# A change to a kernel

A Trainium2 kernel in Tile for eight cores. Each change is traced through the code before it is run; then its result is given, and at the end why.

## The inputs

From the reference program:

~~~python
D_MODEL = 1024
BATCH = 1
SEQ = 512
DEPTH = 1
N_META = 16
BLOCK_Q = 128
A_HEADS = 8
A_HEAD_DIM = 64
A_WIDTH = A_HEADS * A_HEAD_DIM
IDX_HEADS = 8
IDX_DIM = 64
TOPK_MAX = 256
B_HEADS = 8
B_NOPE = 64
B_ROPE = 32
B_V = 64
B_WIDTH = B_HEADS * B_V
Q_LORA = 256
KV_LORA = 128
ROPE_THETA = 10000.0
REL_BUCKETS = 32
REL_MAX_DIST = 128
D_MIX = A_WIDTH + B_WIDTH
IN_SPLITS = (
    A_WIDTH,
    A_WIDTH,
    A_WIDTH,
    A_WIDTH,
    IDX_HEADS * IDX_DIM,
    IDX_DIM,
    IDX_HEADS,
    Q_LORA,
    KV_LORA,
    B_ROPE,
    B_WIDTH,
)
D_IN = sum(IN_SPLITS)
IN_OFFSETS = tuple(int(v) for v in np.cumsum(IN_SPLITS)[:-1])
ALPHA = (2.0 * DEPTH) ** 0.25
BETA = (8.0 * DEPTH) ** -0.25
LN_EPS = 1e-5
RMS_EPS = 1e-6
NEG = float(np.finfo(np.float32).min)
kernel_name = "hymba_dsa_mla_deepnorm"
_drawn_inputs = setup_float32
def setup_float32(seed: int = 0) -> dict:
    key = jax.random.key(0)
    ks = jax.random.split(key, 16)
    f32 = jnp.float32
    nrm = lambda k, shape: jax.random.normal(k, shape, dtype=f32)
    return {
        "x": nrm(ks[0], (BATCH, SEQ, D_MODEL)),
        "meta_tokens": nrm(ks[1], (N_META, D_MODEL)),
        "ln_emb_g": 1.0 + 0.02 * nrm(ks[2], (D_MODEL,)),
        "ln_emb_b": 0.02 * nrm(ks[3], (D_MODEL,)),
        "w_in": nrm(ks[4], (DEPTH, D_MODEL, D_IN)) * D_MODEL ** -0.5,
        "w_uq": nrm(ks[5], (DEPTH, Q_LORA, B_HEADS * (B_NOPE + B_ROPE))) * Q_LORA ** -0.5,
        "q_norm_g": 1.0 + 0.02 * nrm(ks[6], (DEPTH, Q_LORA)),
        "w_ukv": nrm(ks[7], (DEPTH, KV_LORA, B_HEADS * (B_NOPE + B_V))) * KV_LORA ** -0.5,
        "kv_norm_g": 1.0 + 0.02 * nrm(ks[8], (DEPTH, KV_LORA)),
        "rel_bias": 0.2 * nrm(ks[9], (REL_BUCKETS, A_HEADS)),
        "w_out": nrm(ks[10], (DEPTH, D_MIX, D_MODEL)) * (D_MIX ** -0.5) * BETA,
        "ln_post_g": 1.0 + 0.02 * nrm(ks[11], (DEPTH, D_MODEL)),
        "ln_post_b": 0.02 * nrm(ks[12], (DEPTH, D_MODEL)),
    }
def setup_float32(seed=0):
    import zlib
    import numpy as np
    out = dict(_drawn_inputs(seed))
    spreads = {}
    factors = {'ln_emb_g': 2.732,
     'ln_emb_b': 2.824,
     'q_norm_g': 8.0,
     'kv_norm_g': 8.0,
     'rel_bias': 8.0,
     'ln_post_g': 2.829,
     'ln_post_b': 2.887}
    for name, (base, spread) in spreads.items():
        noise = np.random.default_rng([zlib.crc32(name.encode()), seed]).standard_normal(out[name].shape)
        drawn = base * np.exp(spread * noise) if base else spread * noise
        out[name] = __import__('jax').numpy.asarray(drawn.astype(out[name].dtype))
    for name, factor in factors.items():
        out[name] = (out[name] * factor).astype(out[name].dtype)
    return out
def setup_inputs():
    return {k: jnp.asarray(v).astype(jnp.bfloat16) for k, v in setup_float32(0).items()}
~~~

## The kernel

This version passes the check below.

~~~python
import math
from contextlib import ExitStack
import numpy as np
import ml_dtypes
import concourse.bass as bass
from concourse import mybir
from concourse.replica_groups import get_cc_xor_peer_info
BF = mybir.dt.bfloat16
F16 = mybir.dt.float16
F32 = mybir.dt.float32
ACT = mybir.ActivationFunctionType
OP = mybir.AluOpType
AX = mybir.AxisListType
NEGBIG = -1.0e30
NC8 = 8
NO = 624
ALPHA = 2.0 ** 0.25
SCALE_B = 96.0 ** -0.5
GROUPS = [list(range(8))]
def input_shard_spec():
    return {}
def _bucket(d):
    d = np.maximum(d, 0)
    df = np.maximum(d, 1).astype(np.float32)
    large = 16 + (np.log(df / np.float32(16)) / np.float32(math.log(8.0)) * np.float32(16)).astype(np.int32)
    return np.where(d < 16, d, np.minimum(large, 31))
def _tables():
    c = np.arange(8)
    bk = _bucket(np.arange(2048))
    lim = np.zeros((8, 128, 2), np.float32)
    for a in range(4):
        for k in range(32):
            d = np.nonzero(bk == k)[0]
            lo, hi = (d[0], 4096 if k == 31 else d[-1]) if len(d) else (1, 0)
            lim[:, 32 * a + k, 0] = 496 + 8 * a + c - hi
            lim[:, 32 * a + k, 1] = 496 + 8 * a + c - lo
    half, j = np.divmod(np.arange(128), 64)
    ktl, r, ii = np.meshgrid(np.arange(2), np.arange(8), np.arange(16), indexing="ij")
    idx = (8 * (16 * ktl + ii) + r).reshape(-1)[None] + 256 * half[:, None]
    tiny = -((np.arange(512, dtype=np.uint32) + 0x0D80) << 16).view(np.float32)
    cm = np.where(idx[None] <= (8 * j[:, None])[None] + c[:, None, None], tiny[idx][None], NEGBIG)
    jj = np.arange(128) % 16
    r2, ii2 = np.meshgrid(np.arange(8), np.arange(16), indexing="ij")
    k2 = (8 * ii2 + r2).reshape(-1)
    mb = np.where(k2[None, None] > (8 * jj[:, None])[None] + c[:, None, None], NEGBIG, 0.0)
    inv = (10000.0 ** (-np.arange(0, 32, 2, dtype=np.float32) / np.float32(32))).astype(np.float32)
    rp = np.zeros((8, 128, 144), np.float32)
    for cc in range(8):
        pos = np.concatenate([16 + 8 * np.arange(64) + cc, np.arange(16)]).astype(np.float32)
        ang = (pos[None] * inv[:, None]).astype(np.float32)
        co, si = np.cos(ang), np.sin(ang)
        cos32 = np.concatenate([co, co])
        sin32 = np.concatenate([-si, si])
        rp[cc, :, 64:] = np.concatenate([cos32, cos32, sin32, sin32])
        rp[cc, :, :64] = np.concatenate([cos32, sin32, cos32, sin32])[:, :64] * SCALE_B
    q = np.arange(128) % 64
    i2 = (q[:, None] == np.arange(64)[None]).astype(np.float32)
    ident = np.eye(128, dtype=np.float32)
    rw = np.arange(128)
    sl = (rw[:, None] // 16) % 2 == np.arange(2)[None]
    cid = np.concatenate([i2, ident], axis=1).astype(np.float32)
    mb = np.concatenate([np.broadcast_to(mb, (8, 128, 128)), np.broadcast_to(sl[None], (8, 128, 2))], axis=2).astype(np.float32)
    sw = np.roll(np.eye(128, dtype=np.float32), 64, axis=0)
    p32 = np.arange(128) % 32
    sw = np.concatenate([sw, 0.25 * (p32[:, None] == p32[None])], axis=1).astype(np.float32)
    bf = ml_dtypes.bfloat16
    cm = np.concatenate([cm.astype(np.float32).astype(bf), lim.view(bf)], axis=2)
    rp = np.concatenate([rp, np.ascontiguousarray(mb.astype(bf)).view(np.float32)], axis=2)
    return cm, rp, sw.astype(bf), cid.astype(bf)
def kernel(tc, ins, outs):
    nc = tc.nc
    cm_np, rp_np, sw_np, id_np = _tables()
    d_cm = nc.inline_tensor(cm_np, name="k_cm")
    d_rp = nc.inline_tensor(rp_np, name="k_rp")
    d_id = nc.inline_tensor(id_np, name="k_id")
    d_sw = nc.inline_tensor(sw_np, name="k_sw")
    x, meta = ins["x"], ins["meta_tokens"]
    w_in, w_uq, w_ukv, w_out = ins["w_in"], ins["w_uq"], ins["w_ukv"], ins["w_out"]
    out = outs[0]
    with ExitStack() as es, tc.sbuf_pool(name="sb", bufs=1) as sb, \
         tc.psum_pool(name="pj", bufs=6) as ppj, \
         tc.psum_pool(name="sc", bufs=1) as psc:
        def pj(name):
            return ppj.tile([128, 512], F32, name=name, tag="pj")
        def sc(name):
            return psc.tile([128, 1024], F32, name=name, tag="sc")
        def dep(a, b):
            tc.add_manual_dep(a.ins, b.ins.name, mybir.DependencyInfo(mybir.DependencyClass.Sync, mybir.DependencyReason.DATA), reason="order")
        def warm(n, w=512):
            wscr = pj("wscr")
            for _ in range(n):
                nc.tensor.matmul(wscr[:, 0:w], wz[:, 0:128], wz[:, 0:w], start=True, stop=True)
        mm, tr, act, dve, pool = nc.tensor.matmul, nc.tensor.transpose, nc.scalar, nc.vector, nc.gpsimd
        wI = sb.tile([128, 8, 584], BF, name="wI")
        wIv = w_in[0, :, 2048:2632].rearrange("(c p) n -> p c n", p=128)
        gB = sb.tile([80, 1024], BF, name="gB")
        hx = sb.tile([80, 1024], BF, name="hx")
        cid = sb.tile([128, 192], BF, name="cid")
        brow = sb.tile([1, 1024], BF, name="brow")
        prow = sb.tile([3, 128], BF, name="prow")
        grow = sb.tile([128, 1024], BF, name="grow")
        wz = sb.tile([128, 512], BF, name="wz")
        nc.vector.memset(wz[:], 0.0)
        nc.vector.memset(grow[:], 0.0)
        onesq = sb.tile([128, 80], BF, name="onesq")
        nc.vector.memset(onesq[:], 1.0)
        xv = x[0].rearrange("(j c) d -> c j d", c=8)
        for arm in tc.SwitchCoreId(engines=[mybir.EngineType.SP], n=128):
            nc.sync.dma_start(out=hx[0:64, :], in_=xv[arm.logical % 8])
        nc.sync.dma_start(out=cid[:], in_=d_id[:, :])
        nc.sync.dma_start(out=wI[:, 1:8], in_=wIv[:, 1:8])
        pid = nc.partition_id()
        nc.scalar.dma_start(out=wI[:, 0:1], in_=wIv[:, 0:1])
        nc.scalar.dma_start(out=grow[0:1, :], in_=ins["ln_emb_g"].rearrange("(a b) -> a b", a=1))
        rb = sb.tile([128, 8], BF, name="rb")
        nc.gpsimd.dma_start(out=hx[64:80, :], in_=meta[:, :])
        nc.gpsimd.dma_start(out=brow[:], in_=ins["ln_emb_b"].rearrange("(a b) -> a b", a=1))
        nc.gpsimd.dma_start(out=prow[0:2, :], in_=ins["q_norm_g"][0].rearrange("(a b) -> a b", b=128))
        nc.gpsimd.dma_start(out=prow[2:3, :], in_=ins["kv_norm_g"][0].rearrange("(a b) -> a b", b=128))
        nc.gpsimd.dma_start(out=rb[:], in_=ins["rel_bias"][:, :].unsqueeze(0).to_broadcast([4, 32, 8]))
        eps = sb.tile([128, 2], F32, name="eps")
        nc.vector.memset(eps[:, 0:1], 1e-5)
        nc.vector.memset(eps[:, 1:2], 1e-5 / ALPHA ** 2)
        epsw = sb.tile([128, 1], F32, name="epsw")
        nc.scalar.activation(epsw[:], eps[:, 0:1], ACT.Abs_reciprocal_sqrt)
        i2, ident = cid[:, 0:64], cid[:, 64:192]
        wfull = w_in[0].rearrange("(c p) n -> p c n", p=128)
        cmt = sb.tile([128, 260], BF, name="cmt")
        cm, lim = cmt[:, 0:256], cmt[:, 256:260].bitcast(F32)
        nc.sync.dma_start(out=cmt[:], in_=d_cm[bass.ds(pid, 1)].rearrange("c p f -> (c p) f"))
        wC = sb.tile([128, 8, 416], BF, name="wC")
        nc.sync.dma_start(out=wC[:, 0:5], in_=wfull[:, 0:5, 2632:3048])
        oh = sb.tile([128, NO], BF, name="oh")
        def wslice(dst, base, c0=0, c1=8):
            return nc.sync.dma_start(out=dst, in_=wfull[:, c0:c1, base:base + 512].rearrange("p c (h n) -> p c h n", h=8)[:, :, bass.ds(pid, 1), :].rearrange("p c h n -> p c (h n)"))
        late1, lateb, late2, wod = [], [], [], []
        rp = sb.tile([128, 209], F32, name="rp")
        rpq, rpk = rp[:, 0:64], rp[:, 64:144]
        wuq = sb.tile([128, 2, 768], BF, name="wuq")
        wKQ = sb.tile([128, 8, 128], BF, name="wKQ")
        wVa = sb.tile([128, 8, 64], BF, name="wVa")
        wG = sb.tile([128, 8, 128], BF, name="wG")
        wukv = sb.tile([128, 1024], BF, name="wukv")
        mbt = rp[:, 144:209].bitcast(BF)
        mb = mbt[:, 0:128]
        mk = sb.tile([128, 64], BF, name="mk")
        sl = sb.tile([128, 128], BF, name="sl")
        latec = nc.sync.dma_start(out=wC[:, 5:8], in_=wfull[:, 5:8, 2632:3048])
        for c0 in (0, 4):
            late1.append(wslice(wKQ[:, c0:c0 + 4, 0:64], 512, c0, c0 + 4))
            late1.append(wslice(wKQ[:, c0:c0 + 4, 64:128], 0, c0, c0 + 4))
        late1.append(nc.sync.dma_start(out=rp[:], in_=d_rp[bass.ds(pid, 1)].rearrange("c p f -> (c p) f")))
        late1.append(nc.sync.dma_start(out=wuq[:], in_=w_uq[0].rearrange("(c p) n -> p c n", p=128)))
        late1.append(nc.sync.dma_start(out=wukv[:], in_=w_ukv[0]))
        late1.append(wslice(wVa[:], 1024))
        swb = sb.tile([128, 256], BF, name="swb")
        late1.append(nc.sync.dma_start(out=swb[:], in_=d_sw[:, :]))
        lateb.append(wslice(wG[:, :, 0:64], 1536))
        lateb.append(wslice(wG[:, :, 64:128], 3048))
        swp = sb.tile([128, 256], F32, name="swp")
        selg = sb.tile([128, 1024], BF, name="selg")
        wown = sb.tile([128, 1024], BF, name="wown")
        late2.append(nc.sync.dma_start(out=wown[:], in_=w_out[0].rearrange("(k p) n -> k p n", p=128)[bass.ds(pid, 1)].rearrange("k p n -> (k p) n")))
        wO = sb.tile([128, 8, 4, 258], BF, name="wO")
        for k, a0, a1 in [(k, 0, 4) for k in (4, 5, 6, 7)] + [(0, 0, 2), (0, 2, 4)] + [(k, 0, 4) for k in (1, 2, 3)]:
            wod.append(nc.sync.dma_start(out=wO[:, k, a0:a1, 0:256], in_=w_out[0, 128 * k:128 * k + 128].rearrange("p (a d) -> p a d", a=4)[:, a0:a1]))
        lng = sb.tile([128, 2, 256], BF, name="lng")
        for k, nm_ in enumerate(("ln_post_g", "ln_post_b")):
            wod.append(nc.sync.dma_start(out=lng[:, k, :], in_=ins[nm_][0].rearrange("(a d) -> a d", a=4).unsqueeze(1).to_broadcast([4, 32, 256])))
        ones = sb.tile([1, 80], BF, name="ones")
        nc.vector.memset(ones[:], 1.0)
        epsv = sb.tile([128, 4], F32, name="epsv")
        nc.vector.memset(epsv[:, 2:3], -1.0)
        nc.vector.memset(epsv[:, 0:1], -0.5)
        nc.vector.memset(epsv[0:64, 1:2], 1.0)
        nc.vector.memset(epsv[64:128, 1:2], 0.125)
        kig = sb.tile([128, 8, 64], F16, name="kig")
        hTg = sb.tile([128, 8, 8, 64], F16, name="hTg")
        kag = sb.tile([128, 9, 528], F16, name="kag")
        qag = sb.tile([64, 8, 64], F16, name="qag")
        gA = sb.tile([128, 9, 64], F16, name="gA")
        gG = sb.tile([128, 9, 64], F16, name="gG")
        vng = sb.tile([128, 8, 4, 64], F16, name="vng")
        vmg = sb.tile([128, 8, 64], F16, name="vmg")
        kbg = sb.tile([128, 8, 2, 64], F16, name="kbg")
        czg = sb.tile([128, 4, 128], F16, name="czg")
        yg = [sb.tile([128, 8, 256], BF, name="yg0"), sb.tile([128, 8, 256], BF, name="yg1")]
        nc.vector.memset(vmg[:], 0.0)
        wsm = sb.tile([128, 8, 2], F32, name="wsm")
        cc = es.enter_context(tc.collective(replica_groups=GROUPS, sems=10, shared_outs=[
            kig[:], hTg[:], kag[:], qag[:], gA[:], gG[:], vng[:], vmg[64:80], kbg[:], czg[:], wsm[:], yg[0][:], yg[1][:]]))
        s_ki, s_h, s_ka, s_va, s_kb, s_g, s_gA, s_qa, *s_y = cc.sems
        def send(sem, dst, src, inc=0, **kw):
            return inc + cc.remote_dma_broadcast_einops(dst, src, remote_sem=sem, **kw)
        ET = mybir.EngineType
        order = es.enter_context(ExitStack())
        order.enter_context(tc.manual_schedule(engines={ET.PE, ET.DVE, ET.Activation, ET.Pool}))
        rbx = sb.tile([128, 528], BF, name="rbx")
        pool.memset(rbx[:], 0.0)
        PMA = sb.tile([128, 8, 64], F16, name="PMA")
        PMB = sb.tile([128, 8, 64], F16, name="PMB")
        qaz = sb.tile([128, 4, 4, 2, 16], F16, name="qaz")
        pool.memset(qaz[:], 0.0)
        id16 = sb.tile([128, 128], F16, name="id16")
        st = sb.tile([80, 2, 6], F32, name="st")
        mv = sb.tile([80, 2], F32, name="mv")
        rstd = sb.tile([80, 2], F32, name="rstd")
        xg = sb.tile([80, 1024], F16, name="xg")
        pgb = [pj("pgb0"), pj("pgb1")]
        warm(6)
        for i in range(2):
            mm(pgb[i][0:80, :], onesq[:], grow[:, 512 * i:512 * i + 512], start=True, stop=True)
        pzs = [pj("pz0"), pj("pz1")]
        pzv = [p_[:, 0:320].rearrange("p (c n) -> p c n", c=4) for p_ in pzs]
        for c in range(8):
            mm(pzv[c // 4][:, c % 4, :], brow[0:1, 128 * c:128 * c + 128], ones[:], start=(c % 4 == 0), stop=False, skip_group_check=True)
        warm(2)
        act.copy(gB[:, 0:512], pgb[0][0:80, :])
        for i in range(2):
            dve.bn_stats(st[:, i, :], hx[:, 512 * i:512 * i + 512])
        pool.memset(PMB[:], 0.0)
        pool.memset(PMA[:], 0.0)
        nio = sb.tile([128, NO], F32, name="nio")
        pool.iota(nio[:], [[1, NO]], base=0, channel_multiplier=0, allow_small_or_imprecise_dtypes=True)
        avg = sb.tile([128, 1], F16, name="avg")
        pool.memset(avg[:], 1.0 / 1024)
        Pall = sb.tile([128, 8, 64 + 528], F16, name="Pall")
        pool.memset(Pall[:, :, 0:64], 0.0)
        dve.tensor_copy(id16[:], ident)
        dve.bn_aggr(mv[:], st[:])
        dve.tensor_tensor(xg[:, 0:512], hx[:, 0:512], gB[:, 0:512], OP.mult)
        act.activation(rstd[:, 0:1], mv[:, 1:2], ACT.Abs_reciprocal_sqrt, bias=eps[0:80, 0:1])
        act.copy(gB[:, 512:1024], pgb[1][0:80, :])
        d1 = sb.tile([80, 80], F16, name="d1")
        d2 = sb.tile([80, 80], F16, name="d2")
        dve.tensor_scalar(d1[:], id16[0:80, 0:80], rstd[:, 0:1], None, OP.mult)
        dve.tensor_scalar(d2[:], d1[:], mv[:, 0:1], -1.0, OP.mult, OP.mult)
        dve.tensor_tensor(xg[:, 512:1024], hx[:, 512:1024], gB[:, 512:1024], OP.mult)
        hT = sb.tile([128, 8, 64], F16, name="hT")
        hmx = sb.tile([128, 8, 80], F16, name="hmx")
        for i in range(2):
            for k in range(4):
                c = 4 * i + k
                cs = slice(128 * c, 128 * c + 128)
                mm(pzv[i][:, k, :], xg[:, cs], d1[:], start=False, stop=False, skip_group_check=True)
            for k in range(4):
                c = 4 * i + k
                cs = slice(128 * c, 128 * c + 128)
                mm(pzv[i][:, k, :], gB[:, cs], d2[:], start=False, stop=True, skip_group_check=True)
            cs = slice(4 * i, 4 * i + 4)
            if i == 0:
                act.copy(hT[:, cs], pzv[i][:, :, 0:64])
                act.copy(hmx[:, cs, 64:80], pzv[i][:, :, 64:80])
            else:
                dve.tensor_copy(hT[:, cs], pzv[i][:, :, 0:64])
                hev = dve.tensor_copy(hmx[:, cs, 64:80], pzv[i][:, :, 64:80])
        pk = pj("pk")
        for c in range(8):
            for s0 in (0, 64):
                pkl = mm(pk[s0:s0 + 64, 0:64], wI[:, c, 512:576], hT[:, c, :], start=(c == 0), stop=(c == 7))
            if c == 2:
                dep(latec, pkl)
        ki = sb.tile([128, 64], F16, name="ki")
        kev = dve.tensor_scalar(ki[:], pk[:, 0:64], 0.125, None, OP.mult)
        inc = send(s_ki, kig[:], ki[:], repeat="R p f -> S p R f")
        cc.wait_inc(s_ki, inc, acquire=[kig[:]])
        pool.tensor_copy(hmx[:, :, 0:64], hT[:])
        hTs = sb.tile([128, 8, 64], F16, name="hTs")
        pool.tensor_copy(hTs[:], hT[:])
        inc = send(s_h, hTg[:], hTs[:], repeat="R p c f -> S p R c f")
        cc.wait_inc(s_h, inc, acquire=[hTg[:]])
        for d in late1:
            dep(d, kev)
        pq = pj("pq")
        for p in range(4):
            for c in range(8):
                mm(pq[:, 64 * p:64 * p + 64], wI[:, c, 128 * p:128 * p + 128], hT[:, c, :], start=(c == 0), stop=(c == 7))
        oh1 = sb.tile([128, NO], BF, name="oh1")
        dve.tensor_scalar(oh1[:], nio[:], lim[:, 0:1], None, OP.is_ge)
        dve.scalar_tensor_tensor(oh[:], nio[:], lim[:, 1:2], oh1[:], OP.is_le, OP.mult)
        qi = sb.tile([128, 4, 64], F16, name="qi")
        act.copy(qi[:].rearrange("p a b -> p (a b)"), pq[:, 0:256])
        pw = pj("pw")
        wiv = wI[:, :, 576:584].rearrange("p c (a b) -> p c b a", b=2)
        for h2 in range(2):
            for c in range(8):
                mm(pw[64 * h2:64 * h2 + 64, 0:4], hT[:, c, :], wiv[:, c, h2, :], start=(c == 0), stop=(c == 7))
        pT = pj("pT")
        pTb = pT[:, 0:16].bitcast(BF)
        tr(pTb[:, 0:3], prow[:, :], ident[0:3, 0:3])
        wv = sb.tile([128, 4], F32, name="wv")
        act.mul(wv[:], pw[:, 0:4], 8.0 ** -0.5)
        wsel = sb.tile([128, 4, 64], F16, name="wsel")
        pool.tensor_tensor(wsel[:], i2.unsqueeze(1).to_broadcast([128, 4, 64]), wv[:].unsqueeze(2).to_broadcast([128, 4, 64]), OP.mult)
        for a in range(4):
            ps_ = slice(32 * a, 32 * a + 32)
            pool.tensor_copy(rbx[ps_].rearrange("b (g w) -> b g w", w=132)[:, :, 0:128].rearrange("b g (h q) -> b g h q", q=16)[:, :, :, a],
                             rb[ps_].unsqueeze(1).to_broadcast([32, 4, 8]))
        wkr = sb.tile([128, 8, 32], BF, name="wkr")
        pool.tensor_copy(wkr[:, :, 0:16], wC[:, :, 400:416])
        pool.tensor_copy(wkr[:, :, 16:32], wC[:, :, 384:400])
        rr = sb.tile([128, 4, 512], F16, name="rr")
        for p in range(4):
            ps = pj("rel")
            for hf in range(2):
                for h2 in range(2):
                    s0 = 64 * h2
                    mm(ps[s0:s0 + 64, 256 * hf:256 * hf + 256], qi[s0:s0 + 64, p, :],
                       kig[s0:s0 + 64, :, 32 * hf:32 * hf + 32].rearrange("d r (k i) -> d k r i", i=16), start=True, stop=True)
            if p % 2 == 0:
                dve.tensor_scalar(rr[:, p, :], ps[:], 0.0, None, OP.max)
            else:
                act.activation(rr[:, p, :], ps[:], ACT.Relu)
        act.activation(rstd[:, 1:2], mv[:, 1:2], ACT.Exp, scale=0.0)
        pc = pj("pc")
        def latent(c0, c1):
            for c in range(c0, c1):
                mm(pc[0:80, 0:384], hmx[:, c, :], wC[:, c, 0:384], start=(c == 0), stop=(c == 7))
        latent(0, 2)
        psS = pj("psS")
        for n_, p in enumerate((0, 1, 2, 3)):
            for hf in range(2):
                mm(psS[64 * hf:64 * hf + 64, 0:256], wsel[:, p, :], rr[:, p, 256 * hf:256 * hf + 256], start=(n_ == 0), stop=(n_ == 3))
        pkp = pj("pkp")
        wks = [wC[:, :, 384:416], wC[:, :, 384:416], wkr, wkr]
        for c in range(8):
            for b in range(4):
                mm(pkp[32 * b:32 * b + 32, 0:80], wks[b][:, c, :], hmx[:, c, :], start=(c == 0), stop=(c == 7))
        parT = sb.tile([128, 5], F32, name="parT")
        act.copy(parT[:, 0:3], pTb[:, 0:3])
        act.mul(parT[:, 3:4], parT[:, 2:3], SCALE_B)
        pool.tensor_scalar(parT[:, 4:5], parT[:, 2:3], 0.5 / ALPHA, None, OP.mult)
        gkv = parT[:, 2:3]
        latent(2, 8)
        s = sb.tile([128, 256], F32, name="s")
        dve.tensor_tensor(s[:], psS[:, 0:256], cm, OP.add)
        lst = sb.tile([128, 112], F32, name="lst")
        s2 = sb.tile([128, 256], F32, name="s2")
        def rounds():
            for i in range(14):
                cur = s if i == 0 else s2
                yield dve.max(lst[:, 8 * i:8 * i + 8], cur[:])
                if i < 13:
                    yield dve.match_replace(s2[:], lst[:, 8 * i:8 * i + 8], cur[:], -3.0e38)
        chain = rounds()
        def top(n):
            for _ in range(n):
                next(chain, None)
        sq = sb.tile([80, 256], F16, name="sq")
        ss = sb.tile([80, 8], F32, name="ss")
        act.activation(sq[:, 0:128], pc[0:80, 256:384], ACT.Square, scale=128.0 ** -0.5, accum_out=ss[:, 1:2])
        act.activation(sq[:], pc[0:80, 0:256], ACT.Square, scale=1.0 / 16, accum_out=ss[:, 0:1])
        for k in (1, 0):
            pool.tensor_scalar(ss[:, 2 + k:3 + k], ss[:, k:k + 1], 1e-6, None, OP.add)
            pool.tensor_tensor(ss[:, 4 + k:5 + k], ss[:, 2 + k:3 + k], epsv[0:80, 0:1], OP.pow)
        kps = sb.tile([128, 80], F32, name="kps")
        act.copy(kps[:], pkp[:, 0:80])
        cz = sb.tile([80, 256], F16, name="cz")
        vn = sb.tile([80, 128], F16, name="vn")
        idv = ident.rearrange("p (a b j) -> p b a j", a=4, b=2)
        pool.tensor_tensor(mk[:].rearrange("p (a j) -> p a j", a=4), idv[:, 0], idv[:, 1], OP.add)
        kbo = sb.tile([128, 2, 64], F16, name="kbo")
        kbm = sb.tile([128, 2, 16], F16, name="kbm")
        act.mul(vn[:], pc[0:80, 256:384], ss[:, 5:6])
        pool.tensor_tensor(kbo[:, 1, :], kps[:, 0:64], rpk[:, 0:64], OP.mult)
        pool.tensor_tensor(kbm[:, 1, :], kps[:, 64:80], rpk[:, 64:80], OP.mult)
        pool.tensor_copy(sl[:].rearrange("p (a b) -> p a b", a=2), mbt[:, 128:130].unsqueeze(2).to_broadcast([128, 2, 64]))
        bt = sb.tile([128, 576], BF, name="bt")
        pbx = sc("pb")
        pb, pbm = pbx[:, 0:512], pbx[:, 512:1024]
        for G in range(4):
            mm(pb, rbx[:, 128 * G:128 * G + 128], oh[:, 112 - 32 * G:624 - 32 * G].rearrange("b (k i r) -> b k r i", k=4, i=16), start=(G == 0), stop=False)
        for G in range(4):
            mm(pbm[:, 0:64].rearrange("p (k s) -> p k s", s=16), rbx[:, 128 * G:128 * G + 128],
               oh[:, 96 - 32 * G:608 - 32 * G].rearrange("b (k x) -> b k x", k=4)[:, :, 0:16], start=(G == 0), stop=(G == 3))
        pkq = pj("pkq")
        pct = pj("pct")
        pctv = pct[:, 0:120].bitcast(F16).rearrange("p (c n) -> p c n", c=3)
        def head_qk(c0, c1):
            for c in range(c0, c1):
                mm(pkq[:], wKQ[:, c, :], hTg[:, :, c, :], start=(c == 0), stop=(c == 7))
        head_qk(0, 2)
        tr(pctv[:, 2, :], vn[:], id16[0:80, 0:80])
        kbev = act.copy(kbo[:, 0, :], pctv[:, 2, 0:64])
        act.copy(kbm[:, 0, :], pctv[:, 2, 64:80])
        inc = send(s_kb, kbg[:], kbo[:], repeat="R p a f -> S p R a f")
        wuqh = wuq[:].rearrange("p c (h d) -> p c h d", h=8)
        wuqx = wuq[:].rearrange("p c (h d) -> p (c h) d", h=8)
        wqr = sb.tile([128, 2, 8, 32], BF, name="wqr")
        wqrx = wqr[:].rearrange("p c h d -> p (c h) d")
        pool.tensor_copy(wqrx[:, :, 0:16], wuqx[:, :, 80:96])
        pool.tensor_copy(wqrx[:, :, 16:32], wuqx[:, :, 64:80])
        hs4 = sb.tile([128, 4, 64], F32, name="hs4")
        hs2 = sb.tile([128, 2, 64], F32, name="hs2")
        hTr = sb.tile([128, 2, 4, 32], F16, name="hTr")
        for kt in range(4):
            inc = send(s_kb, czg[:, kt, :], vn[16 * kt:16 * kt + 16, :], inc, repeat="R p f -> S (R p) f")
        cc.wait_inc(s_kb, inc, acquire=[kbg[:], czg[:]])
        act.mul(cz[:], pc[0:80, 0:256], ss[:, 4:5])
        wukvh = wukv[:].rearrange("p (h d) -> p h d", h=8)
        pwt = pj("pwt")
        pwtb = pwt[:, 0:256].bitcast(BF).rearrange("p (a n) -> p a n", a=4)
        wukT = sb.tile([128, 4, 128], BF, name="wukT")
        head_qk(2, 5)
        mm(pbx[:, 384:512], ident, mb, start=False, stop=True)
        act.copy(bt[:, 64:576], pb)
        act.copy(bt[:, 0:64].rearrange("p (k s) -> p k s", s=16), pbm[:, 0:64].rearrange("p (k s) -> p k s", s=16)[:, ::-1, :])
        tr(pctv[:, 0, :], cz[:, 0:128], id16[0:80, 0:80])
        tr(pctv[:, 1, :], cz[:, 128:256], id16[0:80, 0:80])
        cqT = sb.tile([128, 2, 64], F16, name="cqT")
        for i in range(2):
            cqev = act.mul(cqT[:, i, :], pctv[:, i, 0:64], parT[:, i:i + 1])
        for d in lateb:
            dep(d, cqev)
        top(9)
        head_qk(5, 8)
        pkm = pj("pkm")
        for c in range(8):
            mm(pkm[0:64, 0:16], wKQ[:, c, 0:64], hmx[:, c, 64:80], start=(c == 0), stop=(c == 7))
        pqn = pj("pqn")
        for p in range(4):
            for c in range(2):
                for h2 in range(2):
                    mm(pqn[64 * h2:64 * h2 + 64, 64 * p:64 * p + 64], wuqh[:, c, 2 * p + h2, 0:64], cqT[:, c, :], start=(c == 0), stop=(c == 1))
        for p in range(4):
            for h2 in range(2):
                tr(pwtb[64 * h2:64 * h2 + 64, p, :], wukvh[:, 2 * p + h2, 0:64], ident)
        kq = sb.tile([128, 528], F16, name="kq")
        vaT = sb.tile([128, 528], F16, name="vaT")
        act.mul(kq[:, 0:512], pkq[:], epsv[:, 1:2])
        kaev = act.copy(kq[0:64, 512:528], pkm[0:64, 0:16])
        qn = sb.tile([128, 4, 64], F16, name="qn")
        act.copy(qn[:].rearrange("p a b -> p (a b)"), pqn[:, 0:256])
        act.copy(wukT[:], pwtb)
        for d in late2:
            dep(d, kaev)
        inq = send(s_qa, qag[:], kq[64:128, 0:512], rearrange="R p (S f) -> S p R f")
        inc = send(s_ka, kag[0:64, 1:9], kq[0:64, :], repeat="R p f -> S p R f")
        inc = send(s_ka, kag[64:128, 0:8], kq[0:64, :], inc, repeat="R p f -> S p R f")
        cc.wait_inc(s_qa, inq, acquire=[qag[:]])
        btx = {}
        def bias_tile(g):
            btx[g] = sb.tile([128, 144 + 128 * g], BF, name=f"btx{g}")
            pool.tensor_copy(btx[g][:, 16:144 + 128 * g], bt[:, 64 + 128 * (3 - g):576])
            pool.tensor_copy(btx[g][:, 0:16], bt[:, 16 * g:16 * g + 16])
        pqp = pj("pqp")
        for h in range(8):
            for c in range(2):
                for b in range(4):
                    mm(pqp[32 * b:32 * b + 32, 64 * h:64 * h + 64], (wuqh[:, c, h, 64:96], wqr[:, c, h, :])[b % 2], cqT[:, c, :], start=(c == 0), stop=(c == 1))
        pva = sc("pva")
        def head_v(k0, k1):
            for k in range(k0, k1):
                for e in range(2):
                    mm(pva[64 * e:64 * e + 64, 0:512], wVa[:, 2 * k + e, :], hTg[:, :, 2 * k + e, :], start=(k == 0), stop=(k == 3))
        pqls = [pj("pql0"), pj("pql1")]
        for p in range(4):
            for h2 in range(2):
                s0 = 64 * h2
                mm(pqls[h2][:, 64 * p:64 * p + 64], wukT[s0:s0 + 64, p, :], qn[s0:s0 + 64, p, :], start=True, stop=True)
        head_v(0, 4)
        for k in range(4):
            for e in range(2):
                mm(pkm[64 * e:64 * e + 64, 16:32], wVa[:, 2 * k + e, :], hmx[:, 2 * k + e, 64:80], start=(k == 0), stop=(k == 3), skip_group_check=True)
        pool.tensor_copy(swp[:], swb[:])
        qps = sb.tile([128, 4, 8, 16], F16, name="qps")
        pqs = sb.tile([128, 4, 8, 16], F32, name="pqs")
        def rope_q(gs):
            act.copy(pqs[:, gs[0]:gs[1] + 1].rearrange("p g h j -> p h g j"), pqp[:].rearrange("p (h g j) -> p h g j", h=8, g=4)[:, :, gs[0]:gs[1] + 1])
            for g in gs[::(1 if gs[0] else -1)]:
                pool.tensor_tensor(qps[:, g], pqs[:, g], rpq[:, 16 * g:16 * g + 16].unsqueeze(1).to_broadcast([128, 8, 16]), OP.mult)
        rope_q((2, 3))
        top(10)
        ql = sb.tile([128, 4, 8, 16], F16, name="ql")
        for h2 in range(2):
            act.mul(ql[:].rearrange("p g (a b) j -> p b a g j", b=2)[:, h2], pqls[h2][:, 0:256].rearrange("p (h g j) -> p h g j", h=4, g=4), parT[:, 3:4])
        rope_q((0, 1))
        act.copy(vaT[:, 0:512].rearrange("p (k r i) -> p k r i", k=4, r=8), pva[:, 0:512].rearrange("p (r k i) -> p k r i", r=8, k=4))
        act.copy(vaT[:, 512:528], pkm[:, 16:32])
        def keys(v, kts):
            return v[:, :, 0:16 * kts].rearrange("d r (k i) -> d k r i", i=16)
        def soft(name, g, src, nm):
            n = 16 + 128 * (g + 1)
            P = Pall[:, 4 * (name == "A") + g]
            l = sb.tile([128, 2], F32, name="l" + name, tag="l", bufs=4)
            act.activation(P[:, 64:64 + n], src, ACT.Exp, bias=nm[:, 0:1], accum_out=l[:, 0:1])
            dg = sb.tile([128, 128], F16, name="dg" + name, tag="dg", bufs=4)
            return P, dg, l
        def inv(Pd):
            P, dg, l = Pd
            dve.reciprocal(l[:, 1:2], l[:, 0:1])
            dve.tensor_scalar(dg[:], id16[:], l[:, 1:2], None, OP.mult)
        def flip(g, P, dg, pt, pmeta):
            for kt in range(g + 1):
                mm(pt[:, 128 * kt:128 * kt + 128], P[:, 80 + 128 * kt:208 + 128 * kt], dg[:], start=True, stop=True)
            mm(pmeta, P[:, 0:128], dg[:], start=True, stop=True)
        def out_T(eng, PT, g, pt):
            o = PT[:, 0:g + 1, :, 16 * g:16 * g + 16]
            i = pt[:, 0:128 * (g + 1)].rearrange("p (k h j) -> p k h j", k=g + 1, h=8)
            if eng == 1:
                dve.tensor_copy(o, i)
            else:
                act.copy(o, i)
        PTB = sb.tile([128, 4, 8, 64], F16, name="PTB")
        spare, qs = {}, {}
        def room(name, g):
            n = 128 * (g + 1)
            if g == 3:
                t = sc(name)
                return t[:, 496:512], t[:, 512:1024], t[:, 496:1024]
            t = pj(name)
            if g == 2:
                spare[name] = t[:, 400:512]
            return t[:, 0:16], t[:, 16:16 + n], t[:, 0:16 + n]
        def b_scores(g):
            tm, tk, ta = room("sB", g)
            n = 128 * (g + 1)
            lq = ql[:, g].rearrange("p h j -> p (h j)")
            lp = qps[:, g].rearrange("p h j -> p (h j)")
            mm(tm, lq, kbm[:, 0, :], start=True, stop=False, skip_group_check=True)
            mm(tm, lp, kbm[:, 1, :], start=False, stop=True, skip_group_check=True)
            mm(tk, lq, keys(kbg[:, :, 0], g + 1), start=(g == 3), stop=False, skip_group_check=True)
            mm(tk, lp, keys(kbg[:, :, 1], g + 1), start=False, stop=False, skip_group_check=True)
            mm(tk[:, n - 128:n], ident, mb, start=False, stop=True, skip_group_check=True)
            return ta
        def b_max(g):
            nm = sb.tile([128, 1], F32, name="nmB", tag="nm", bufs=4)
            dve.tensor_reduce(nm[:], qs[g], AX.X, OP.max, negate=True)
            return soft("B", g, qs[g], nm)
        def b_flip(g, Pd, pt=None, cp=True):
            if pt is None:
                pt = pj("ptB")
            flip(g, Pd[0], Pd[1], pt, pm[:, 128 * g:128 * g + 128])
            if cp:
                out_T(0, PTB, g, pt)
        vas = sb.tile([128, 4, 64], F16, name="vas")
        vam = sb.tile([16, 64], F16, name="vam")
        def va_send():
            pvt = pj("pvt")
            pvv = pvt[:, 0:320].rearrange("p (k d) -> p k d", d=64)
            for kt in range(4):
                mm(pvv[:, kt, :], vaT[:, 128 * kt:128 * kt + 128], i2, start=True, stop=True)
            mm(pvv[0:16, 4, :], vaT[:, 512:528], i2, start=True, stop=True)
            act.copy(vas[:], pvv[:, 0:4, :])
            vaev = act.copy(vam[:], pvv[0:16, 4, :])
            for d in wod[:5]:
                dep(d, vaev)
        def pinv(Pd):
            P, dg, l = Pd
            pool.tensor_tensor(l[:, 1:2], l[:, 0:1], epsv[:, 2:3], OP.pow)
            pool.tensor_scalar(dg[:], id16[:], l[:, 1:2], None, OP.mult)
        slot = {}
        def a_scores(g):
            if g == 1:
                t = pj("sA01")
                slot[0] = t[:, 0:16], t[:, 16:144], t[:, 0:144]
                slot[1] = t[:, 144:160], t[:, 160:416], t[:, 144:416]
            elif g == 2:
                slot[g] = room("sA", g)
            tm, tk, ta = slot[g]
            for p in range(4):
                lq = qaz[:, g, p].rearrange("d a j -> d (a j)")
                mm(tm[32 * p:32 * p + 32], lq, kag[:, 2 * p + 1, 512:528], start=(g in (1, 2)), stop=False, skip_group_check=True)
                mm(tk[32 * p:32 * p + 32], lq, keys(kag[:, 2 * p + 1, 0:512].rearrange("d (r i) -> d r i", r=8), g + 1), start=False, stop=False, skip_group_check=True)
        def a_bias(g):
            tm, tk, ta = slot[g]
            mm(ta, ident, btx[g][:], start=False, stop=True, skip_group_check=True)
        qaz2 = qaz[:].rearrange("d g p a j -> d a p g j")
        def rcp(Pd):
            dve.reciprocal(Pd[2][:, 1:2], Pd[2][:, 0:1])
        def adiag(Pd):
            pool.tensor_tensor(Pd[1][:], id16[:], Pd[2][:, 1:2].to_broadcast([128, 128]), OP.mult)
        for h2 in range(2):
            pool.tensor_copy(qaz2[64 * h2:64 * h2 + 64, h2], qag[:].rearrange("d (p b) (g j) -> d b p g j", b=2, g=4)[:, h2])
        bias_tile(2)
        bias_tile(1)
        qs[2] = b_scores(2)
        qs[3] = b_scores(3)
        top(1)
        pB = {2: b_max(2)}
        top(1)
        va_send()
        cc.wait_inc(s_ka, inc, acquire=[kag[:]])
        inc = send(s_va, vng[:], vas[:], repeat="R p k f -> S p R k f")
        inc = send(s_va, vmg[64:80], vam[:], inc, repeat="R p f -> S p R f")
        cc.wait_inc(s_va, inc, acquire=[vng[:], vmg[64:80]])
        pB[3] = b_max(3)
        qs[1] = b_scores(1)
        qs[0] = b_scores(0)
        rcp(pB[2])
        adiag(pB[2])
        top(1)
        pB[1] = b_max(1)
        top(1)
        pB[0] = b_max(0)
        for g in (3, 1, 0):
            rcp(pB[g])
            adiag(pB[g])
            top(1)
        pool.tensor_copy(selg[:].rearrange("p (x r i) -> p x r i", r=8, i=16), ident.rearrange("p (x i) -> p x i", i=16).unsqueeze(2).to_broadcast([128, 8, 8, 16]))
        bias_tile(0)
        pool.tensor_tensor(hs4[:], hT[:, 0:4], hT[:, 4:8], OP.add)
        pool.tensor_tensor(hs2[:], hs4[:, 0:2], hs4[:, 2:4], OP.add)
        for H in range(2):
            hs_ = [hs2[:, k, 32 - 32 * H:64 - 32 * H].unsqueeze(1).to_broadcast([128, 4, 32]) for k in range(2)]
            pool.tensor_tensor(hTr[:, H], hs_[0], hs_[1], OP.add)
        top(27)
        pgt = pj("pgt")
        for c in range(8):
            mm(pgt[:], wG[:, c, :], hTg[:, :, c, :], start=(c == 0), stop=(c == 7))
        th = sb.tile([128, 512], F32, name="th")
        gs = sb.tile([128, 512], F16, name="gs")
        pm = pj("pmB")
        slot[3] = room("sA", 3)
        act.copy(slot[3][2], bt[:, 48:576])
        b_flip(2, pB[2])
        b_flip(3, pB[3])
        pt01 = pj("ptB01")
        b_flip(1, pB[1], pt01[:, 128:384], False)
        a_scores(2)
        b_flip(0, pB[0], pt01[:, 0:128], False)
        out_T(0, PTB, 1, pt01[:, 128:384])
        out_T(0, PTB, 0, pt01[:, 0:128])
        act.activation(th[:], pgt[:], ACT.Tanh, scale=0.5)
        act.copy(PMB[64:80].rearrange("p h (g j) -> p g h j", g=4), pm[64:80, :].rearrange("p (g h j) -> p g h j", g=4, h=8))
        wsu = sb.tile([128, 2], F32, name="wsu")
        act.activation(wown[:, 0:512], wown[:, 0:512], ACT.Copy, scale=1.0 / 1024, accum_out=wsu[:, 0:1])
        dve.tensor_scalar(wown[:, 512:1024], wown[:, 512:1024], 1.0 / 1024, 0.0, OP.mult, OP.add, accum_out=wsu[:, 1:2])
        pO = spare["sA"]
        mm(pO, swp[:, 0:128], lst[:], start=False, stop=True, skip_group_check=True)
        a_scores(3)
        pctx = pj("pctx")
        pcv = pctx[:].rearrange("p (h j) -> p h j", h=8)
        for kt in range(4):
            mm(pcv[:, :, 16 * kt:64], czg[:, kt, :], PTB[:, kt, :, 16 * kt:64], start=(kt == 0), stop=False, skip_group_check=True)
        mrg = sb.tile([128, 112], F32, name="mrg")
        dve.tensor_tensor(mrg[:], lst[:, ::-1], pO, OP.max)
        mix = sb.tile([128, 8, 64], F16, name="mix")
        thr = sb.tile([128, 1], F32, name="thr")
        dve.tensor_reduce(thr[:], mrg[:], AX.X, OP.min)
        mneg = sb.tile([128, 256], BF, name="mneg")
        dve.tensor_scalar(mneg[:], s[:], thr[:, 0:1], NEGBIG, OP.is_lt, OP.mult)
        gev = dve.scalar_tensor_tensor(gs[:], th[:], 1.0, pgt[:], OP.add, OP.mult)
        for d in wod[5:]:
            dep(d, gev)
        inc = send(s_g, wsm[:], wsu[:], repeat="R p f -> S p R f")
        for h2 in range(2):
            inc = send(s_g, gG[64 * h2:64 * h2 + 64, 1 - h2:9 - h2], gs[64:128, :], inc, rearrange="R p (S f) -> S p R f")
        ing = 0
        for h2 in range(2):
            ing = send(s_gA, gA[64 * h2:64 * h2 + 64, 1 - h2:9 - h2], gs[0:64, :], ing, rearrange="R p (S f) -> S p R f")
        cc.wait_inc(s_g, inc, acquire=[gG[:], wsm[:]])
        cc.wait_inc(s_gA, ing, acquire=[gA[:]])
        def a_mask(g):
            tk = slot[g][1]
            n = 128 * (g + 1)
            for hf in range(2):
                m = min(256, n - 256 * hf)
                if m > 0:
                    mm(tk[:, 256 * hf:256 * hf + m], selg[:, 512 * hf + 128 * g:512 * hf + 128 * g + 128],
                       mneg[:, 0:m], start=False, stop=True, skip_group_check=True)
        ctx = sb.tile([128, 8, 64], F16, name="ctx")
        a_mask(3)
        mm(pctx[:], vn[:], PMB[0:80].rearrange("p h j -> p (h j)"), start=False, stop=True, skip_group_check=True)
        act.mul(ctx[:].rearrange("p a b -> p (a b)"), pctx[:], parT[:, 4:5])
        a_bias(2)
        a_mask(2)
        a_scores(1)
        a_scores(0)
        a_bias(1)
        a_mask(1)
        a_bias(0)
        a_mask(0)
        pob = pj("pob")
        for p in range(4):
            for h2 in range(2):
                mm(pob[64 * h2:64 * h2 + 64, 64 * p:64 * p + 64], wukvh[:, 2 * p + h2, 64:128], ctx[:, 2 * p + h2, :], start=True, stop=True)
        PTA = sb.tile([128, 4, 8, 64], F16, name="PTA")
        Pd = {}
        nms = {}
        def a_max(g):
            nms[g] = sb.tile([128, 1], F32, name="nmA", tag="nm", bufs=4)
            dve.tensor_reduce(nms[g][:], slot[g][2], AX.X, OP.max, negate=True)
        def a_exp(g):
            Pd[g] = soft("A", g, slot[g][2], nms[g])
        gtm = [t_[:, 1:9].rearrange("p (a b) j -> p b a j", b=2)[:, 0] for t_ in (gA, gG)]
        gn = sb.tile([128, 4, 64], F32, name="gn")
        rls = {}
        def rl_(g):
            rls[g] = sb.tile([128, 64], F16, name=f"rls{g}")
            pool.tensor_tensor(rls[g][:], mk[:], Pd[g][2][:, 1:2].to_broadcast([128, 64]), OP.mult)
        def prl_mm(g):
            for i in range(4):
                ps_ = slice(32 * i, 32 * i + 32)
                mm(prl[g < 2][ps_, 0:256].rearrange("p (a j) -> p a j", a=4)[:, :, 16 * g:16 * g + 16], sl[:, ps_], rls[g][:], start=True, stop=True, skip_group_check=True)
        def gnorm(H):
            b0 = 32 - 32 * H
            dve.tensor_tensor(gn[:, :, b0:b0 + 32], prl[H][:, 0:256].rearrange("p (a j) -> p a j", a=4)[:, :, b0:b0 + 32], gtm[0][:, :, b0:b0 + 32], OP.mult)
        pts = {}
        def a_flip(g):
            if g == 0:
                pts[0], pts[1] = pts[1][:, 256:384], pts[1][:, 0:256]
            else:
                pts[g] = pj("ptA")
            flip(g, Pd[g][0], id16, pts[g], pma[:, 128 * (g ^ 2):128 * (g ^ 2) + 128])
        def pma_copy(H):
            (act.copy if H else dve.tensor_copy)(PMA[64:80, :, 32 - 32 * H:64 - 32 * H].rearrange("p h (g j) -> p g h j", g=2),
                     pma[64:80, 256 * H:256 * H + 256].rearrange("p (g h j) -> p g h j", g=2, h=8))
        def resid(H, pout):
            b0 = 32 - 32 * H
            for i in range(4):
                for c in range(2):
                    mm(pout[32 * i:32 * i + 32, 128 * c:128 * c + 128], hT[:, 2 * i + c, b0:b0 + 32], id16[:], start=(c == 0), stop=False, skip_group_check=True)
        def rmean(H, pout):
            mm(pout[:, 256:257], hTr[:, H].rearrange("p a j -> p (a j)"), avg[:], start=False, stop=False, skip_group_check=True)
        def pv(H):
            poa = pj("poa")
            b0 = 32 - 32 * H
            for kt in range(4 - 2 * H):
                lo = max(b0, 16 * kt)
                for p in range(4):
                    for h2 in range(2):
                        h = 2 * p + h2
                        mm(poa[64 * h2:64 * h2 + 64, 32 * p + lo - b0:32 * p + 32], vng[:, h, kt, :], PTA[:, kt, h, lo:b0 + 32],
                           start=(kt == 0 and p == 0), stop=False, skip_group_check=True)
            for p in range(4):
                for h2 in range(2):
                    h = 2 * p + h2
                    mm(poa[64 * h2:64 * h2 + 64, 32 * p:32 * p + 32], vmg[:, h, :], PMA[:, h, b0:b0 + 32], start=False, stop=True, skip_group_check=True)
            return poa
        def pv_mix(H, poa):
            b0 = 32 - 32 * H
            dve.scalar_tensor_tensor(mix[:, 0:4, b0:b0 + 32], poa[:, 0:128].rearrange("p (a j) -> p a j", a=4), 0.5 / ALPHA, gn[:, :, b0:b0 + 32], OP.mult, OP.mult)
        def proj(H, pout, ks, last, c0=0, c1=257):
            b0 = 32 - 32 * H
            for k in ks:
                for i in range(4):
                    mm(pout[32 * i:32 * i + 32, c0:c1], mix[:, k, b0:b0 + 32], wO[:, k, i, c0:c1], start=False, stop=(last and k == ks[-1]), skip_group_check=True)
        def norm(H, pout):
            sq2 = sb.tile([128, 256], F16, name=f"sq2{H}")
            me = sb.tile([128, 4], F32, name=f"me{H}")
            y1 = sb.tile([128, 256], F32, name=f"y1{H}")
            yo = sb.tile([128, 256], BF, name=f"yo{H}")
            pst = pj("pst")
            yield
            act.activation(sq2[:], pout[:, 0:256], ACT.Square, scale=1.0 / 16, accum_out=me[:, 0:1])
            dve.tensor_scalar(me[:, 1:2], pout[:, 256:257], pout[:, 256:257], 1e-5 / ALPHA ** 2, OP.mult, OP.subtract)
            yield
            dve.scalar_tensor_tensor(y1[:], pout[:, 0:256], pout[:, 256:257], lng[:, 0, :], OP.subtract, OP.mult)
            for i in range(4):
                mm(pst[32 * i:32 * i + 32, 0:1], swp[:, 128 + 32 * i:160 + 32 * i], me[:, 0:1], start=True, stop=True)
            yield
            act.activation(me[:, 3:4], pst[:, 0:1], ACT.Abs_reciprocal_sqrt, scale=-1.0, bias=me[:, 1:2])
            dve.scalar_tensor_tensor(yo[:], y1[:], me[:, 3:4], lng[:, 1, :], OP.mult, OP.add)
            yield yo
        ov = out[0].rearrange("(j c) (a d) -> a j c d", c=8, a=4)
        def deliver(H, yo):
            b0 = 32 - 32 * H
            for arm in tc.SwitchCoreId(engines=[ET.Pool, ET.SP, ET.Activation][:2 + H], n=128):
                r = arm.logical % 8
                to = get_cc_xor_peer_info(arm.logical, r)
                cc.remote_dma(yg[H][:, r, :], yo[:], remote_sem=s_y[H], pid=to.peer_pid, routing_id=to.peer_routing_id, dma_engine_mask=to.peer_dma_mask)
                if r == 0:
                    total = sum(bin(get_cc_xor_peer_info(arm.logical + q, q).peer_dma_mask).count("1") for q in range(8))
                    cc.wait_inc(s_y[H], total, acquire=[yg[H][:]])
                    ygv = yg[H][:]
                    for a_ in range(0, 4, 2):
                        (nc.sync, nc.scalar)[H * a_ // 2].dma_start(out=ov[a_:a_ + 2, b0:b0 + 32], in_=yg[H][32 * a_:32 * a_ + 64])
        po = [pj("pout0")]
        pma = pj("pmA")
        def gateb(H):
            b0 = 32 - 32 * H
            dve.tensor_tensor(mix[:, 4:8, b0:b0 + 32], pob[:, 0:256].rearrange("p (a j) -> p a j", a=4)[:, :, b0:b0 + 32], gtm[1][:, :, b0:b0 + 32], OP.mult)
        for g in (3, 2, 1, 0):
            a_max(g)
        a_exp(3)
        a_exp(2)
        a_exp(1)
        for h2 in range(4):
            pool.tensor_tensor(wO[:, :, h2, 256:257], wsm[:, :, 0:1], wsm[:, :, 1:2], OP.add)
        rcp(Pd[3])
        rl_(3)
        gateb(0)
        rcp(Pd[2])
        rl_(2)
        resid(0, po[0])
        a_flip(3)
        a_flip(2)
        out_T(1, PTA, 3, pts[3])
        out_T(0, PTA, 2, pts[2])
        pma_copy(0)
        pS = sc("pout1")
        po.append(pS[:, 0:512])
        prl = [pS[:, 512:1024]]
        resid(1, po[1])
        proj(0, po[0], (4, 5, 6, 7), False)
        prl_mm(3)
        prl_mm(2)
        rcp(Pd[1])
        rl_(1)
        a_exp(0)
        act.activation(epsv[:, 3:4], eps[:, 1:2], ACT.Abs_reciprocal_sqrt)
        rcp(Pd[0])
        rl_(0)
        gnorm(0)
        gateb(1)
        pv_mix(0, pv(0))
        prl.append(pj("prl1"))
        prl_mm(1)
        prl_mm(0)
        a_flip(1)
        a_flip(0)
        rmean(0, po[0])
        rmean(1, po[1])
        out_T(1, PTA, 1, pts[1])
        out_T(1, PTA, 0, pts[0])
        pma_copy(1)
        proj(0, po[0], (0, 1, 2, 3), True)
        gnorm(1)
        n0 = norm(0, po[0])
        next(n0)
        next(n0)
        pv_mix(1, pv(1))
        proj(1, po[1], (4,), False)
        next(n0)
        proj(1, po[1], (5, 6, 7), False)
        proj(1, po[1], (0, 1, 2, 3), True)
        yo0 = next(n0)
        order.close()
        deliver(0, yo0)
        with tc.manual_schedule(engines={ET.PE, ET.DVE, ET.Activation, ET.Pool}):
            *_, yo1 = norm(1, po[1])
        deliver(1, yo1)
~~~

## The check

Each version is built for the chip and then run in the instruction-level simulator with its race detector on. The run must end, and the outputs must be finite and agree with the reference within bounds. A version can fail by a data race, a semaphore race, a deadlock, NaN or inf, wrong values, a read of memory that it has not written, or a refusal by the build. The simulator fills memory that was never written with NaN and refuses most reads of bytes that still belong to an earlier tile. Tile gives a tile its slot at its first write; tiles of one tag take their slots in the order in which the code first writes them, while other ready work may be reordered; a deadlock over slots is found when the kernel is built. The race detector takes semaphore waits and drains, with what follows from them, as order. Queue order serves between TensorE's matmuls and transposes, except in the row-tile case below; on another engine it does not order a compute instruction's write after an earlier compute instruction's read, whatever the distance. It also counts as data races, when nothing orders them, two engines on one PSUM bank and 32-partition quadrant, reads included; two matmuls from different row tiles of one tiling mode into one bank and quadrant; and two Pool instructions in which different Q7 cores both read or both write the same 16 partitions, the cores being counted from each operand's start partition. A wait on an engine's compute instruction covers its earlier compute instructions. Most reads of SBUF or PSUM bytes last written under another tensor's name are refused, padding included.

## Change 1, to the kernel above

~~~diff
--- before.py
+++ after.py
@@ -453,11 +453,12 @@
             for k in range(k0, k1):
                 for e in range(2):
                     mm(pva[64 * e:64 * e + 64, 0:512], wVa[:, 2 * k + e, :], hTg[:, :, 2 * k + e, :], start=(k == 0), stop=(k == 3))
-        pqls = [pj("pql0"), pj("pql1")]
+        pql = pj("pql")
+        pqlv = pql[:].rearrange("p (g h j) -> p g h j", g=4, h=8)
         for p in range(4):
             for h2 in range(2):
                 s0 = 64 * h2
-                mm(pqls[h2][:, 64 * p:64 * p + 64], wukT[s0:s0 + 64, p, :], qn[s0:s0 + 64, p, :], start=True, stop=True)
+                mm(pqlv[:, :, 2 * p + h2], wukT[s0:s0 + 64, p, :], qn[s0:s0 + 64, p, :], start=True, stop=True, skip_group_check=True)
         head_v(0, 4)
         for k in range(4):
             for e in range(2):
@@ -472,8 +473,7 @@
         rope_q((2, 3))
         top(10)
         ql = sb.tile([128, 4, 8, 16], F16, name="ql")
-        for h2 in range(2):
-            act.mul(ql[:].rearrange("p g (a b) j -> p b a g j", b=2)[:, h2], pqls[h2][:, 0:256].rearrange("p (h g j) -> p h g j", h=4, g=4), parT[:, 3:4])
+        act.mul(ql[:].rearrange("p g h j -> p (g h j)"), pql[:], parT[:, 3:4])
         rope_q((0, 1))
         act.copy(vaT[:, 0:512].rearrange("p (k r i) -> p k r i", k=4, r=8), pva[:, 0:512].rearrange("p (r k i) -> p k r i", r=8, k=4))
         act.copy(vaT[:, 512:528], pkm[:, 16:32])
~~~

### Trace

1. The diff, hunk by hunk.
 - Hunk 1: tiles `pql0` and `pql1` (tag "pj", one bank each) become one tile `pql`, with a view `pqlv` of `g=4, h=8, j=16`. The eight matmuls now write `pqlv[:, :, 2 * p + h2]`, with `skip_group_check=True` added.
 - Hunk 2: two strided `act.mul` into `ql`, one per old bank, become one flat `act.mul` over 512 columns with `parT[:, 3:4]`.
 - No semaphore or DMA changes. Tag "pj" has one tile fewer in its sequence.

2. Shapes and indices. `pqlv[:, :, h]` is [128, 4, 16] with g step 128 and j step 1, so 64 columns. The moving operand `qn[s0:s0 + 64, p, :]` has 64 columns q = 16g + j. Column q lands at 128g + 16h + j.
 First trip p=0, h2=0: h=0, columns 0–15, 128–143, 256–271, 384–399. Middle trip p=2, h2=1: h=5, columns 80–95, 208–223 and so on. Last trip p=3, h2=1: h=7, columns 112–127 up to 496–511.
 The eight outputs tile all 512 columns exactly. 512 fp32 is 2 KiB, one bank. No column is left unwritten.

3. Does the flat scaling keep the layout? `ql` is [128, 4, 8, 16], flattened as (g h j), which is the order of `pql`. Both sides hold 512 elements, and the scalar is still `parT[:, 3:4]`. `b_scores` reads `ql[:, g]` as before. ScalarE reads PSUM and writes fp16 to SBUF, both legal. This closes on `ql[:].rearrange("p g h j -> p (g h j)"), pql[:]`.

4. Do the `start=True` flags damage neighbours in the shared bank? Each start clears written bits over the whole bank, not data. Each output is one matmul with `start=True, stop=True`, and nothing accumulates on it later, so earlier heads' values survive a clear. By value alone the bank would end up correct.

5. Which part of the array does each matmul use? For h2=0, `s0 = 0`: the stationary operand is `wukT[0:64, p, :]`, 64 rows by 128 columns, and the moving operand is `qn[0:64, p, :]`. For h2=1 both start at partition 64. The Trainium skill's TensorE page takes the row position from where the operands start in SBUF, so h2=0 is row tile 0 and h2=1 is row tile 64, in one tiling mode (K=64, M=128). Both write partitions 0–127, hence all four quadrants.

6. Does anything order the two row tiles? The issue order is p=0 h2=0, p=0 h2=1, p=1 h2=0, and so on: eight matmuls alternating row tiles, with no other instruction and no wait between them. Their columns are disjoint, so no value dependence exists either.
 In the old code `pqls[h2]` sent row tile 0 to one bank and row tile 64 to the other. Now all eight enter one bank. The Trainium skill's PSUM page says two TensorE writes from different row tiles of one tiling mode into one bank and quadrant raise a collision, whether the columns coincide or not, and that software must keep them apart. Each matmul here writes 64 fp32 columns.
 Tile gives a same-bank pair of TensorE instructions queue order only, and the stated check excepts row tiles from queue order. `skip_group_check=True` concerns accumulation groups and adds no wait. The suspicion stands: p=0 h2=0 against p=0 h2=1 is an unordered pair in one bank and quadrant.

7. Is there an innocent counterpart to test the rule on? The `rel` loop also uses row tiles 0 and 64 in one bank, but its outputs are `ps[s0:s0 + 64, ...]`: quadrants 0–1 for the first and 2–3 for the second. That separation is missing here, since `wukT[..., p, :]` has 128 columns and fills every quadrant.

8. Remaining places. Slots: `pql` is first written before `sB` and the later "pj" tiles, its one reader is the `act.mul`, and that waits only for these matmuls and `parT`, written long before. One fewer "pj" tile is demanded, so no cycle appears. ScalarE reads the bank after all eight writes through the tile dependence. `spare` and `slot` hold other tiles and are untouched.

9. Weighing. Layout, bits, slots and operand legality close. The row-tile conflict in the `pql` bank lies in straight-line code and is present on every schedule, since no wait is placed between consecutive TensorE instructions there. The forecast is a data race reported at the second `pql` matmul, before any output is compared.

Verdict before the run: it fails with a data race (chance of passing: 4 in 100).

### Result

The version failed with a data race.

~~~text
concourse.bass_interp.WorkerRaceCondition: Worker process crashed during simulation: 1 (exit code 1), 2 (exit code 1), 3 (exit code 1), 4 (exit code 1), 5 (exit code 1), 6 (exit code 1), 7 (exit code 1)
Worker 1 raised bass_rust.PsumBankConflict: PSUM bank conflict (core 0): PE WRITE(pql_777) and the earlier PE WRITE(pql_777) both use PSUM bank 5, partitions 0-31, and nothing orders them: the earlier instruction is PE instruction #560 and engine PE is only synchronized with PE instructions through #430. PSUM collision: two Tensor Engine matmuls from different row tiles (stationary operands at SBUF partitions 0 and 64, tiling mode 64x128) write the same PSUM bank quadrant (partitions 0-127 and 0-127) without ordering. The PE array runs different row tiles of one tiling mode concurrently; on tr [cut]
Prior Instruction I-778 :  PE Matmult out=[dt.float32@pql_777_set:[[512, 128], [128, 4], [1, 16]]] in=[dt.float16@qn_704_set:[[256, 64], [1, 64]], dt.bfloat16@wukT_642_set:[[512, 64], [1, 128]]] start_tensor_calc=True stop_tensor_calc=True tile_size=(64, 128) tile_position=(0, 0) ldweights=False  layer=timed_kernel
Current Instruction I-779 :  PE Matmult out=[dt.float32@pql_777_set+16:[[512, 128], [128, 4], [1, 16]]] in=[dt.float16@qn_704_set+16384:[[256, 64], [1, 64]], dt.bfloat16@wukT_642_set+32768:[[512, 64], [1, 128]]] start_tensor_calc=True stop_tensor_calc=True tile_size=(64, 128) tile_position=(64, 0) ldweights=False  layer=timed_kernel
Prior Instruction Traceback:
File "kernel.py", line 461, in kernel
mm(pqlv[:, :, 2 * p + h2], wukT[s0:s0 + 64, p, :], qn[s0:s0 + 64, p, :], start=True, stop=True, skip_group_check=True)
~~~

## Trying a fix

Step 6 found it: I-778 and I-779 (h2=0 and 1), row tiles 0 and 64 in mode 64x128, write `pql_777`, bank 5, partitions 0-31 foremost; #560 is the earlier, PE is synchronized only through #430. The message's prose is cut. Zero-padded 128-row operands put all eight in one row tile.

~~~diff
--- before.py
+++ after.py
@@ -202,4 +202,6 @@
         qaz = sb.tile([128, 4, 4, 2, 16], F16, name="qaz")
         pool.memset(qaz[:], 0.0)
+        qn = sb.tile([128, 2, 4, 64], F16, name="qn")
+        pool.memset(qn[:], 0.0)
         id16 = sb.tile([128, 128], F16, name="id16")
         st = sb.tile([80, 2, 6], F32, name="st")
@@ -430,6 +432,7 @@
         act.mul(kq[:, 0:512], pkq[:], epsv[:, 1:2])
         kaev = act.copy(kq[0:64, 512:528], pkm[0:64, 0:16])
-        qn = sb.tile([128, 4, 64], F16, name="qn")
-        act.copy(qn[:].rearrange("p a b -> p (a b)"), pqn[:, 0:256])
+        for h2 in range(2):
+            s0 = 64 * h2
+            act.copy(qn[s0:s0 + 64, h2].rearrange("p a b -> p (a b)"), pqn[s0:s0 + 64, 0:256])
         act.copy(wukT[:], pwtb)
         for d in late2:
@@ -458,6 +461,5 @@
         for p in range(4):
             for h2 in range(2):
-                s0 = 64 * h2
-                mm(pqlv[:, :, 2 * p + h2], wukT[s0:s0 + 64, p, :], qn[s0:s0 + 64, p, :], start=True, stop=True, skip_group_check=True)
+                mm(pqlv[:, :, 2 * p + h2], wukT[:, p, :], qn[:, h2, p, :], start=True, stop=True, skip_group_check=True)
         head_v(0, 4)
         for k in range(4):
~~~

All eight matmuls now span 128 rows from partition 0, so queue order serves in the shared bank. The other head's rows of `wukT` are finite and meet zeros, so each product is unchanged. `qn` grows by 512 bytes per partition; its early Pool memset precedes both ScalarE copies through a tile dependence. The bank keeps its single flat reader. The remaining risk is a second fault that the early stop hid, such as one from the shifted "pj" slots; it looks small. Chance of passing: 91 in 100.

The patched version passed the check.

The pass confirms that one row tile for all eight matmuls clears the conflict, and that the shared bank and flat scaling give right values; the patched version was not run on a chip. The patch cures the fault and keeps the merged bank and the flat scaling. It gives up the overlap of two row tiles, and adds 512 bytes per partition, a Pool memset and a second ScalarE copy, which offsets the one ScalarE instruction that the change removed. Giving each row tile its own bank would also serve, but gives up the merge.

## Why change 1 failed

The rule that decides the case stands in the message and on the Trainium skill's PSUM page: matmuls from different row tiles of one tiling mode may not write one bank and quadrant without synchronization, and TensorE queue order does not serve there. Before the change, `pqls[h2]` protected these lines by giving each row tile its own bank.

A chip would be harmed: the PSUM page reports error 1004 measured at 4 or more fp32 columns per matmul, and each matmul of the failing version writes 64. This kernel on a chip: not run.

The trace in hindsight. The forecast of the failure was right. Step 6 decided it, on the row tiles and quadrants set out in step 5: it named the p=0 pair that the simulator reports. Step 7 is sound: the `rel` outputs `ps[s0:s0 + 64, ...]` keep to separate quadrants.

The failing run settles that disjoint columns and `skip_group_check=True` give no protection. It stopped at the conflict and showed no values. The patched version keeps the output view, the `start=True` flags and the flat `act.mul`, so its pass bears out the layout of steps 2 and 3 and the flags of step 4. Step 8's claim of no slot cycle was borne out: a deadlock over slots is found when the kernel is built, and the failing version already reached the simulator. No second fault showed once the first was gone.

To carry over. When matmul outputs from operands at different SBUF start partitions are merged into one PSUM tile, check whether they share a bank and a 32-partition quadrant; disjoint columns and TensorE queue order do not keep different row tiles of one tiling mode apart.
